# A change to a kernel

A Trainium2 kernel in Tile for eight cores. Each change is traced through the code before it is run; then its result is given, and at the end why.

## The inputs

From the reference program:

~~~python
D_MODEL = 2048
BATCH = 1
SEQ = 1024
DEPTH = 1
CHUNK = 64
EPS = 1e-6
S5_WIDTH = D_MODEL // 2
S5_GROUP = 16
S5_GROUPS = S5_WIDTH // S5_GROUP
S5_STATE = 64
S5_DT_MIN = 1e-3
S5_DT_MAX = 1e-1
RET_HEADS = 8
RET_WIDTH = D_MODEL // 2
RET_V_HEAD = RET_WIDTH // RET_HEADS
RET_QK_HEAD = RET_V_HEAD // 2
RET_QK = RET_HEADS * RET_QK_HEAD
ROPE_BASE = 10000.0
COL_SIZES = (S5_WIDTH, S5_WIDTH, RET_QK, RET_QK, RET_WIDTH, RET_WIDTH, D_MODEL, D_MODEL)
IN_COLS = 2 * S5_WIDTH + 2 * RET_QK + 2 * RET_WIDTH + 2 * D_MODEL
SPLIT_IDX = (S5_WIDTH,
             2 * S5_WIDTH,
             2 * S5_WIDTH + RET_QK,
             2 * S5_WIDTH + 2 * RET_QK,
             2 * S5_WIDTH + 2 * RET_QK + RET_WIDTH,
             2 * S5_WIDTH + 2 * RET_QK + 2 * RET_WIDTH,
             2 * S5_WIDTH + 2 * RET_QK + 2 * RET_WIDTH + D_MODEL)
kernel_name = "hybrid_s5_retention_gated_block"
_drawn_inputs = setup_float32
def setup_float32(seed: int = 0) -> dict:
    key = jax.random.key(0)
    ks = jax.random.split(key, 20)
    f32 = jnp.float32
    nrm = lambda k, s: jax.random.normal(k, s, f32)
    x = nrm(ks[0], (BATCH, SEQ, D_MODEL))
    norm_pre = 1.0 + 0.01 * nrm(ks[1], (DEPTH, D_MODEL))
    w_in = nrm(ks[2], (DEPTH, D_MODEL, IN_COLS)) * D_MODEL ** -0.5
    lam_re = -0.5 + 0.01 * nrm(ks[3], (DEPTH, S5_GROUPS, S5_STATE))
    lam_im = (math.pi * jnp.arange(S5_STATE, dtype=f32))[None, None, :] + 0.01 * nrm(ks[4], (DEPTH, S5_GROUPS, S5_STATE))
    log_step = jax.random.uniform(ks[5], (DEPTH, S5_GROUPS), f32, math.log(S5_DT_MIN), math.log(S5_DT_MAX))
    s5_b_re = nrm(ks[6], (DEPTH, S5_GROUPS, S5_STATE, S5_GROUP)) * (2 * S5_GROUP) ** -0.5
    s5_b_im = nrm(ks[7], (DEPTH, S5_GROUPS, S5_STATE, S5_GROUP)) * (2 * S5_GROUP) ** -0.5
    s5_c_re = nrm(ks[8], (DEPTH, S5_GROUPS, S5_GROUP, S5_STATE)) * (2 * S5_STATE) ** -0.5
    s5_c_im = nrm(ks[9], (DEPTH, S5_GROUPS, S5_GROUP, S5_STATE)) * (2 * S5_STATE) ** -0.5
    s5_d = nrm(ks[10], (DEPTH, S5_WIDTH))
    w_glu = nrm(ks[11], (DEPTH, S5_WIDTH, S5_WIDTH)) * S5_WIDTH ** -0.5
    b_glu = 0.01 * nrm(ks[12], (DEPTH, S5_WIDTH))
    w_proj_s5 = nrm(ks[13], (DEPTH, S5_WIDTH, D_MODEL)) * S5_WIDTH ** -0.5
    w_proj_ret = nrm(ks[14], (DEPTH, RET_WIDTH, D_MODEL)) * RET_WIDTH ** -0.5
    w_out = nrm(ks[15], (DEPTH, D_MODEL, D_MODEL)) * D_MODEL ** -0.5
    norm_post = 1.0 + 0.01 * nrm(ks[16], (DEPTH, D_MODEL))
    return {"x": x, "norm_pre": norm_pre, "w_in": w_in, "lam_re": lam_re, "lam_im": lam_im,
            "log_step": log_step, "s5_b_re": s5_b_re, "s5_b_im": s5_b_im, "s5_c_re": s5_c_re,
            "s5_c_im": s5_c_im, "s5_d": s5_d, "w_glu": w_glu, "b_glu": b_glu,
            "w_proj_s5": w_proj_s5, "w_proj_ret": w_proj_ret, "w_out": w_out, "norm_post": norm_post}
def setup_float32(seed=0):
    import zlib
    import numpy as np
    out = dict(_drawn_inputs(seed))
    spreads = {}
    factors = {'norm_pre': 10.707,
     'lam_re': 64.0,
     'lam_im': 17.397,
     'log_step': 18.164,
     's5_b_re': 34.561,
     's5_b_im': 33.483,
     's5_c_re': 34.828,
     's5_c_im': 35.524,
     'b_glu': 28.37,
     'norm_post': 46.858}
    for name, (base, spread) in spreads.items():
        noise = np.random.default_rng([zlib.crc32(name.encode()), seed]).standard_normal(out[name].shape)
        drawn = base * np.exp(spread * noise) if base else spread * noise
        out[name] = __import__('jax').numpy.asarray(drawn.astype(out[name].dtype))
    for name, factor in factors.items():
        out[name] = (out[name] * factor).astype(out[name].dtype)
    return out
def setup_inputs():
    return {k: jnp.asarray(v).astype(jnp.bfloat16) for k, v in setup_float32(0).items()}
~~~

## The kernel

This version passes the check below. Parts that the changes do not touch are left out, as marked.

~~~python
import math
import numpy as np
import ml_dtypes
import concourse.bass as bass
from concourse import mybir
from concourse.libnrt import CoreAddress, get_dma_mask_from_physical
from concourse.replica_groups import logical_to_physical_core_id
BF = mybir.dt.bfloat16
F32 = mybir.dt.float32
AF = mybir.ActivationFunctionType
OP = mybir.AluOpType
AX = mybir.AxisListType
G8 = [list(range(8))]
CORES = ("core_a", "core_b", "hbm")
EPS = 1e-6
MAGIC = 12582912.0
TWO_PI = 2.0 * math.pi
C1 = 6.28125
C2 = float(np.float32(TWO_PI - 6.28125))
C3 = float(TWO_PI - 6.28125 - C2)
INV2PI = 1.0 / TWO_PI
KV = list(range(9)) + list(range(7, -1, -1))
NK = len(KV)
def input_shard_spec():
    return {
        "lam_re": (None, CORES, None),
        "lam_im": (None, CORES, None),
        "log_step": (None, CORES),
        "s5_b_re": (None, CORES, None, None),
        "s5_b_im": (None, CORES, None, None),
        "s5_c_re": (None, CORES, None, None),
        "s5_c_im": (None, CORES, None, None),
        "s5_d": (None, CORES),
        "w_glu": (None, None, CORES),
        "b_glu": (None, CORES),
        "w_proj_s5": (None, None, CORES),
        "w_proj_ret": (None, None, CORES),
        "w_out": (None, None, CORES),
        "norm_post": (None, CORES),
    }
def _consts():
    p = np.arange(128)
    cb = np.zeros((128, 2432), np.float32)
    cb[:, 0:128] = np.eye(128)
    perm = np.zeros((128, 128))
    for base in (0, 64):
        for d in range(32):
            perm[base + d + 32, base + d] = -1.0
            perm[base + d, base + d + 32] = 1.0
    cb[:, 128:256] = perm
    cb[:, 256:384] = 1.0 / 128.0
    inv = 10000.0 ** (-np.arange(0, 64, 2, dtype=np.float64) / 64)
    ang = inv[(p % 32)][:, None] * np.arange(1024)[None, :]
    sc = np.where(p < 64, 1.0, 0.125)[:, None]
    cb[:, 384:1408] = np.cos(ang) * sc
    cb[:, 1408:2432] = np.sin(ang) * sc
    g = np.log1p(-np.exp2(-5.0 - np.arange(8)))
    i = np.arange(128)
    hb = np.zeros((8, 128, 256), np.float32)
    same = (i[:, None] // 64) == (i[None, :] // 64)
    dist = np.abs(i[:, None] - i[None, :])
    keep = same | (i[:, None] < i[None, :])
    for h in range(8):
        hb[h, :, 0:128] = np.where(keep, np.exp(dist * g[h]), 0.0)
        hb[h, :, 128:256] = np.exp((i + 1.0) * g[h])[None, :]
    hf = np.zeros((8, 128, 2), np.float32)
    for h in range(8):
        hf[h, :, 0] = np.exp((127.0 - i) * g[h])
        hf[h, :, 1] = np.exp(128.0 * g[h])
    cf = np.zeros((128, 4 + NK + 128), np.float32)
    cf[:, 0] = np.where(p < 64, math.pi / 2, 0.0)
    cf[:, 1] = np.where(p < 64, 0.0, -math.pi / 2)
    cf[:, 2] = np.where(p < 64, 1.0, -1.0)
    cf[:, 3] = EPS
    cf[:, 4:4 + NK] = np.array(KV)[None, :]
    cf[:, 4 + NK:] = np.arange(128)[None, :]
    bf = ml_dtypes.bfloat16
    return cb.astype(bf), hb.astype(bf), hf, cf
def kernel(tc, ins, outs):
    nc = tc.nc
    out = outs[0]
    cb_np, hb_np, hf_np, cf_np = _consts()
    cb_d = nc.inline_tensor(cb_np, name="cst_common")
    hb_d = nc.inline_tensor(hb_np, name="cst_head_b")
    hf_d = nc.inline_tensor(hf_np, name="cst_head_f")
    cf_d = nc.inline_tensor(cf_np, name="cst_f")
    sy, sc, ve, gp, te = nc.sync, nc.scalar, nc.vector, nc.gpsimd, nc.tensor
    with tc.sbuf_pool(name="sb", bufs=1) as sb, tc.psum_pool(name="ps", bufs=8) as pp:
        cnt = [0]
        TAGS = dict(
            w4=(5, "w_u w_qk w_v w_zs w_zr w_glu w_ps w_pr w_o0 w_o1"),
            w8=(4, "w_gs w_gr g_all0 g_all1 m_all0 m_all1"),
            hT=(4, "hT0 hT1 hT2 hT3 m_all2 m_all3 fa_c fa_d"),
            s4=(7, "bb x_my h_my hT_my ta tb argc kc ct_t st_t vv vt wv ort st trig x_res fa0 fa1 fa2 fa3"),
            s2=(8, "kth kzz kph kphr ktmp snk mt junk2 bba uT qk u2 gT zs_s zr_s qs_ k0 qx pm stb osq gsig kzt cw sw"),
            s1=(3, "c_s m0 m1 m2 m3 m4"),
            s1b=(4, "gm f0 f1 f2 f3 f4 ft jk"),
            pz=(5, "qj p_w pj_w kt zr yr ys"),
        )
        tag_of = {n: (t, b) for t, (b, ns) in TAGS.items() for n in ns.split()}
        def S(shape, dt, name):
            cnt[0] += 1
            if name in tag_of:
                t, b = tag_of[name]
                return sb.tile(shape, dt, name="%s_%d" % (name, cnt[0]), tag=t, bufs=b)
            return sb.tile(shape, dt, name=name)
        def bank(dt=F32):
            cnt[0] += 1
            return pp.tile([128, 512] if dt == F32 else [128, 1024], dt, name="b%d" % cnt[0], tag="bank")
        def after(inst, prev):
            tc.add_manual_dep(inst.ins, prev.ins.name, mybir.DependencyInfo(mybir.DependencyClass.Sync, mybir.DependencyReason.DATA), reason="load order")
            return inst
        with tc.manual_schedule(engines={mybir.EngineType.PE, mybir.EngineType.Activation, mybir.EngineType.DVE, mybir.EngineType.SP, mybir.EngineType.Pool}):
            pid = sy.partition_id()
            x_my = S([128, 2048], BF, "x_my")
            for n in range(2):
                sy.dma_start(out=x_my[:, n * 1024:(n + 1) * 1024], in_=ins["x"][0, bass.ds(pid * 128, 128), n * 1024:(n + 1) * 1024])
            warm = S([128, 2], F32, "warm")
            ve.memset(warm[:], 1.0)
            sc.activation(out=warm[:, 1:2], in_=warm[:, 0:1], func=AF.Sqrt)
            cb = S([128, 384], BF, "cb")
            sy.dma_start(out=cb[:], in_=cb_d[:, 0:384])
            ident, perm, ones = cb[:, 0:128], cb[:, 128:256], cb[:, 256:384]
            npre = S([16, 128], BF, "npre")
            sy.dma_start(out=npre[:], in_=ins["norm_pre"][0].rearrange("(k p) -> k p", p=128))
            cf = S([128, 4 + NK + 128], F32, "cf")
            sy.dma_start(out=cf[:], in_=cf_d[:])
            lamn = S([8, 4, 64], BF, "lamn")
            lsb = S([128, 8], BF, "lsb")
            sc.dma_start(out=lamn[:, 0, :], in_=ins["lam_re"][0])
            sc.dma_start(out=lamn[:, 2, :], in_=ins["lam_im"][0])
            sc.dma_start(out=lsb[:], in_=ins["log_step"][0:1, :].broadcast_to([128, 8]))
            cn = S([128, 4, 64], BF, "cn")
            sc.dma_start(out=cn[:, 0, :], in_=ins["s5_c_re"][0].rearrange("g h p -> (g h) p"))
            sc.dma_start(out=cn[:, 2, :], in_=ins["s5_c_im"][0].rearrange("g h p -> (g h) p"))
            w = ins["w_in"][0].rearrange("(k p) c -> p k c", p=128)
            w_u = S([128, 16, 128], BF, "w_u")
            w_qk = S([128, 16, 128], BF, "w_qk")
            w_v = S([128, 16, 128], BF, "w_v")
            def load_a(k0_, k1_, dep=None):
                ks = slice(k0_, k1_)
                for t, c, off, width in ((w_u, 0, 0, 128), (w_qk, 0, 2048, 64), (w_qk, 64, 2560, 64), (w_v, 0, 3072, 128)):
                    d = sy.dma_start(out=t[:, ks, c:c + width], in_=w[:, ks, bass.ds(pid * width + off, width)])
                    if dep is not None:
                        after(d, dep)
            load_a(0, 4)
            load_a(4, 8)
            bre = S([128, 8, 16], BF, "bre")
            bim = S([128, 8, 16], BF, "bim")
            for t, nm in ((bre, "s5_b_re"), (bim, "s5_b_im")):
                for hf_ in (0, 64):
                    sy.dma_start(out=t[hf_:hf_ + 64], in_=ins[nm][0].rearrange("g p h -> p g h"))
            def wcols(name, off, width, dep=None):
                t = S([128, 16, width], BF, name)
                d = sy.dma_start(out=t[:], in_=w[:, :, bass.ds(pid * width + off, width)])
                if dep is not None:
                    after(d, dep)
                return t
            eps = cf[:, 3:4]
            junk2 = S([128, 1024], BF, "junk2")
            junk = S([128, 1024], BF, "junk2")
            ssq = S([128, 4], F32, "ssq")
            for n in range(2):
                c0 = n * 1024
                sc.activation(out=junk[:, n * 512:(n + 1) * 512], in_=x_my[:, c0:c0 + 512], func=AF.Square, accum_out=ssq[:, n:n + 1])
                ve.scalar_tensor_tensor(out=junk2[:, n * 512:(n + 1) * 512], in0=x_my[:, c0 + 512:c0 + 1024], scalar=1.0, in1=x_my[:, c0 + 512:c0 + 1024],
                                        op0=OP.mult, op1=OP.mult, accum_out=ssq[:, 2 + n:3 + n])
            npT = bank(BF)
            te.transpose(out=npT[:, 0:16], in_=npre[:], identity=ident[0:16, 0:16])
            rst = S([128, 3], F32, "rst")
            ve.tensor_reduce(out=rst[:, 0:1], in_=ssq[:], axis=AX.X, op=OP.add)
            gpre = S([128, 16], F32, "gpre")
            ve.tensor_copy(out=gpre[:], in_=npT[:, 0:16])
            sc.activation(out=rst[:, 1:2], in_=rst[:, 0:1], func=AF.Sqrt, bias=eps, scale=1.0 / 2048)
            ve.reciprocal(out=rst[:, 2:3], in_=rst[:, 1:2])
            h_my = S([128, 2048], BF, "h_my")
# ... lines 177 to 182 left out
            PIECES = ((0, 2), (2, 4), (4, 8), (8, 12), (12, 16))
            NP = len(PIECES)
            def scale_h(eng, c0, c1):
                if eng is sc:
                    sc.activation(out=h_my[:, c0:c1], in_=x_my[:, c0:c1], func=AF.Copy, scale=rst[:, 2:3])
                else:
                    ve.tensor_scalar(out=h_my[:, c0:c1], in0=x_my[:, c0:c1], scalar1=rst[:, 2:3], scalar2=None, op0=OP.mult)
            scale_h(ve, 0, 512)
            scale_h(sc, 1024, 1536)
            scale_h(ve, 512, 1024)
            scale_h(sc, 1536, 2048)
            cc_cm = tc.collective(replica_groups=G8, shared_outs=[t[:] for t in hTq + g_all + yr_all + ys_all], sems=NP + 7)
            cc = cc_cm.__enter__()
            evac = []
            tb_ = []
            for (k0_, k1_) in PIECES:
                nk = k1_ - k0_
                pb = bank(BF)
                for k in range(k0_, k1_):
                    te.transpose(out=pb[:, (k - k0_) * 128:(k - k0_ + 1) * 128], in_=h_my[:, k * 128:(k + 1) * 128], identity=ident)
# ... lines 203 to 206 left out
                for k in range(k0_, k1_):
                    inc += cc.remote_dma_broadcast_einops(
                        hk(k).rearrange("p (r t) -> p r t", r=8), hT_my[:, k, :],
                        remote_sem=cc.sems[len(evac) - 1], repeat="R p f -> S p R f",
                        local_sem=cc.sems[NP + 6])
                tb_.append(inc)
            for i, (k0_, k1_) in enumerate(PIECES):
                cc.wait_inc(cc.sems[i], tb_[i], acquire=[hTq[k0_ // 4][:, k0_ % 4:(k0_ % 4) + k1_ - k0_, :]])
            load_a(8, 12, evac[4])
            load_a(12, 16, evac[4])
            def gather(slot, dst, src):
                i = cc.remote_dma_broadcast_einops(dst, src, remote_sem=cc.sems[NP + slot], repeat="R p f -> S p R f")
                cc.wait_inc(cc.sems[NP + slot], i, acquire=[dst])
            w_zs = wcols("w_zs", 1024, 128, evac[4])
            dsk = S([16, 128], BF, "dsk")
# ... lines 222 to 224 left out
            hb = S([128, 256], BF, "hb")
            hf = S([128, 2], F32, "hf")
            sy.dma_start(out=hb[:], in_=hb_d[bass.ds(pid, 1)].rearrange("o p c -> (o p) c"))
            sy.dma_start(out=hf[:], in_=hf_d[bass.ds(pid, 1)].rearrange("o p c -> (o p) c"))
            dmask, xi = hb[:, 0:128], hb[:, 128:256]
            zeta, g128 = hf[:, 0:1], hf[:, 1:2]
            trig = S([128, 2048], BF, "trig")
            sy.dma_start(out=trig[:], in_=cb_d[:, 384:2432])
            cos_t, sin_t = trig[:, 0:1024], trig[:, 1024:2048]
            w_zr = wcols("w_zr", 4096, 128)
            w_gs = wcols("w_gs", 5120, 256)
            w_gr = wcols("w_gr", 7168, 256)
            kt = S([128, 8, 128], BF, "kt")
            gp.memset(kt[:], 0.0)
            ub = [bank(), bank()]
            qb = [bank(), bank()]
            vb = [bank(), bank()]
            def group_a(k):
                for j in range(8):
                    te.matmul(ub[j // 4][:, (j % 4) * 128:(j % 4 + 1) * 128],
                              lhsT=hk(k).rearrange("p (c j) -> p c j", j=8)[:, :, j], rhs=w_u[:, k, :],
                              start=(k == 0 and j % 4 == 0), stop=(k == 15), skip_group_check=True)
                for n in range(2):
                    te.matmul(qb[n][:], lhsT=w_qk[:, k, :], rhs=hk(k)[:, n * 512:(n + 1) * 512], start=(k == 0), stop=(k == 15))
                for t in range(8):
                    te.matmul(vb[t // 4][:, (t % 4) * 128:(t % 4 + 1) * 128],
                              lhsT=hk(k)[:, t * 128:(t + 1) * 128], rhs=w_v[:, k, :],
                              start=(k == 0 and t % 4 == 0), stop=(k == 15), skip_group_check=True)
            ve.tensor_copy(out=lamn[:].rearrange("g (a b) p -> g a b p", b=2)[:, :, 1, :], in_=lamn[:].rearrange("g (a b) p -> g a b p", b=2)[:, :, 0, :])
            ve.tensor_copy(out=cn[:].rearrange("g (a b) p -> g a b p", b=2)[:, :, 1, :], in_=cn[:].rearrange("g (a b) p -> g a b p", b=2)[:, :, 0, :])
            lamT = bank(BF)
            te.transpose(out=lamT[:, 0:8], in_=lamn[:, 0:2, :].rearrange("g i p -> g (i p)"), identity=ident[0:8, 0:8])
            te.transpose(out=lamT[:, 8:16], in_=lamn[:, 2:4, :].rearrange("g i p -> g (i p)"), identity=ident[0:8, 0:8])
            cT = bank(BF)
            te.transpose(out=cT[:, 0:128], in_=cn[:, 0:2, :].rearrange("g i p -> g (i p)"), identity=ident)
            te.transpose(out=cT[:, 128:256], in_=cn[:, 2:4, :].rearrange("g i p -> g (i p)"), identity=ident)
            for k in range(16):
                group_a(k)
            c_s = S([128, 2, 8, 16], F32, "c_s")
            ve.tensor_scalar(out=c_s[:].rearrange("p a g h -> p (a g h)"), in0=cT[:, 0:256], scalar1=cf[:, 2:3], scalar2=None, op0=OP.mult)
            lam = S([128, 16], F32, "lam")
            ve.tensor_copy(out=lam[:], in_=lamT[:, 0:16])
            lr, li = lam[:, 0:8], lam[:, 8:16]
            sm = S([128, 24, 8], F32, "sm")
            smn = [0]
            def small():
                smn[0] += 1
                return sm[:, smn[0] - 1, :]
# ... lines 273 to 276 left out
            ve.tensor_tensor(out=ang, in0=li, in1=step, op=OP.mult)
            def reduce_angle(dst, src, tmp, terms, eng=ve):
                eng.tensor_scalar(out=tmp, in0=src, scalar1=INV2PI, scalar2=MAGIC, op0=OP.mult, op1=OP.add)
                ve.tensor_scalar(out=tmp, in0=tmp, scalar1=-MAGIC, scalar2=None, op0=OP.add)
                cur = src
                for c in terms:
                    ve.scalar_tensor_tensor(out=dst, in0=tmp, scalar=-c, in1=cur, op0=OP.mult, op1=OP.add)
                    cur = dst
                ve.tensor_scalar(out=dst, in0=dst, scalar1=3.1415925, scalar2=-3.1415925, op0=OP.min, op1=OP.max)
# ... lines 286 to 289 left out
            reduce_angle(th8, t8s, small(), (C1, C2))
            argc = S([128, 1024], F32, "argc")
            kc = S([128, 1024], F32, "kc")
            ct_t = S([128, 8, 128], F32, "ct_t")
            st_t = S([128, 8, 128], F32, "st_t")
            gp.tensor_tensor(out=argc[:].rearrange("p (g c) -> p g c", g=8), in0=th8.unsqueeze(2).broadcast_to([128, 8, 128]),
                             in1=cf[:, 4 + NK:].unsqueeze(1).broadcast_to([128, 8, 128]), op=OP.mult)
            gp.tensor_scalar(out=kc[:], in0=argc[:], scalar1=INV2PI, scalar2=MAGIC, op0=OP.mult, op1=OP.add)
            gp.tensor_scalar(out=kc[:], in0=kc[:], scalar1=-MAGIC, scalar2=-TWO_PI, op0=OP.add, op1=OP.mult)
            gp.tensor_tensor(out=argc[:], in0=argc[:], in1=kc[:], op=OP.add)
            f3 = lambda t: t[:].rearrange("p g c -> p (g c)")
            kv = cf[:, 4:4 + NK]
            kvb = kv.unsqueeze(1).broadcast_to([128, 8, NK])
# ... lines 303 to 317 left out
            sn, sh, s2 = small(), small(), small()
            sc.activation(out=sn, in_=th, func=AF.Sin)
            sc.activation(out=sh, in_=th, func=AF.Sin, scale=0.5)
            snk = S([128, 2, 8, NK], F32, "snk")
            sc.activation(out=snk[:], in_=kphr[:], func=AF.Sin)
            r8 = mag[:, :, 8]
            sc.activation(out=f3(st_t), in_=argc[:], func=AF.Sin, scale=1.0 - 1e-5)
            sc.activation(out=kc[:], in_=argc[:], func=AF.Sin, scale=0.5)
            e_t = S([128, 2, 8, NK], F32, "e_t")
            ve.tensor_tensor(out=e_t[:], in0=snk[:], in1=mag[:].unsqueeze(1).broadcast_to([128, 2, 8, NK]), op=OP.mult)
            E1, E2 = e_t[:, 0], e_t[:, 1]
            em, om = small(), small()
            ve.tensor_scalar(out=om, in0=tn, scalar1=-1.0, scalar2=1.0, op0=OP.mult, op1=OP.add)
            ve.reciprocal(out=om, in_=om)
            ve.scalar_tensor_tensor(out=em, in0=tn, scalar=2.0, in1=om, op0=OP.mult, op1=OP.mult)
# ... lines 333 to 365 left out
            ve.tensor_copy(out=bbs[64:128], in_=bbi[64:128])
            def outer(dst, a0, e0, a1, e1, ks, nk, op):
                ta = S([128, 8, nk, 16], F32, "ta")
                tb = S([128, 8, nk, 16], F32, "tb")
                sh4 = [128, 8, nk, 16]
                ve.tensor_tensor(out=ta[:], in0=a0.unsqueeze(2).broadcast_to(sh4), in1=e0[:, :, ks:ks + nk].unsqueeze(3).broadcast_to(sh4), op=OP.mult)
                gp.tensor_tensor(out=tb[:], in0=a1.unsqueeze(2).broadcast_to(sh4), in1=e1[:, :, ks:ks + nk].unsqueeze(3).broadcast_to(sh4), op=OP.mult)
                f4 = lambda t: t[:].rearrange("p g k h -> p (g k h)")
                if op == "sub":
                    ve.tensor_tensor(out=f4(dst), in0=f4(ta), in1=f4(tb), op=OP.subtract)
                else:
                    ve.scalar_tensor_tensor(out=f4(dst), in0=f4(ta), scalar=-1.0, in1=f4(tb), op0=OP.mult, op1=OP.subtract)
            bba = S([128, 8, 8, 16], BF, "bba")
            outer(bba, bbr, E1, bbi, E2, 9, 8, "sub")
            ve.tensor_tensor(out=kc[:], in0=kc[:], in1=kc[:], op=OP.mult)
            ve.tensor_scalar(out=f3(ct_t), in0=kc[:], scalar1=-2.0, scalar2=1.0, op0=OP.mult, op1=OP.add)
            cab = S([128, 8, 9, 16], BF, "cab")
            outer(cab, c_s[:, 0], E1, c_s[:, 1], E2, 0, 9, "sub")
            qj = S([128, 8, 8, 16], BF, "qj")
            outer(qj, c_s[:, 0], E2, c_s[:, 1], E1, 1, 8, "negadd")
            def evac_a():
                uT = S([128, 8, 8, 16], BF, "uT")
                for n in range(2):
                    sc.copy(out=uT[:, :, n * 4:(n + 1) * 4, :].rearrange("p g j h -> p j g h"),
                            in_=ub[n][:].rearrange("p (j g h) -> p j g h", j=4, g=8))
                qk = S([128, 1024], BF, "qk")
                v_sb = S([128, 8, 128], BF, "v_sb")
                for n in range(2):
                    ve.tensor_copy(out=qk[:, n * 512:(n + 1) * 512], in_=qb[n][:])
                    sc.copy(out=v_sb[:, n * 4:(n + 1) * 4, :].rearrange("p t e -> p (t e)"), in_=vb[n][:])
                return uT, qk, v_sb
            uT, qk, v_sb = evac_a()
            def proj_unit(wt, c0, n):
                b = bank()
                for k in range(16):
                    te.matmul(b[:], lhsT=wt[:, k, c0:c0 + 128], rhs=hk(k)[:, n * 512:(n + 1) * 512], start=(k == 0), stop=(k == 15))
                return b
# ... lines 403 to 405 left out
            zrg = S([128, 1024], BF, "zr_s")
            def silu_unit(wt, t, sg_, n):
                b = proj_unit(wt, 0, n)
                r = slice(n * 512, (n + 1) * 512)
                sc.activation(out=sg_[:, r], in_=b[:], func=AF.Sigmoid)
                ve.tensor_tensor(out=t[:, r], in0=b[:], in1=sg_[:, r], op=OP.mult)
            sg = S([128, 2, 2, 1024], BF, "sg")
            def gate_unit(M, a, n):
                b = proj_unit((w_gs, w_gr)[a], M * 128, n)
                sc.activation(out=sg[:, M, a, n * 512:(n + 1) * 512], in_=b[:], func=AF.Sigmoid)
# ... lines 416 to 530 left out
            for n in range(2):
                ob = bank()
                for t4 in range(4):
# ... lines 534 to 536 left out
                    if t:
                        te.matmul(o, lhsT=stb[:, t, :], rhs=qx[:, t, :], start=False, stop=True, skip_group_check=True)
                obs.append(ob)
            gb = bank(BF)
            gate_b = proj_unit(w_gs, 0, 0)
            for t in range(8):
                te.transpose(out=gb[:, t * 128:(t + 1) * 128], in_=gT[:, t].rearrange("p g h -> p (g h)"), identity=ident)
            cc.wait_inc(cc.sems[NP + 6], 16 * gp.remote_dma_broadcast_local_sem_inc, acquire_for_writing=[hT_my[:]], block_collective=True)
            g_my = S([128, 1024], BF, "g_my")
            for n in range(2):
                ve.tensor_copy(out=g_my[:, n * 512:(n + 1) * 512].rearrange("p (c t) -> p t c", t=8),
                               in_=gb[:].rearrange("p (t c) -> p t c", t=8)[:, :, n * 64:(n + 1) * 64])
                gather(n, g_all[n][:], g_my[:, n * 512:(n + 1) * 512])
            for n in range(2):
                sc.activation(out=osq[:, n * 512:(n + 1) * 512], in_=obs[n][:], func=AF.Square)
# ... lines 552 to 564 left out
            w_glu = S([128, 8, 128], BF, "w_glu")
            sy.dma_start(out=w_glu[:], in_=ins["w_glu"][0].rearrange("(k p) c -> p k c", p=128))
            w_ps = S([128, 8, 256], BF, "w_ps")
            sy.dma_start(out=w_ps[:], in_=ins["w_proj_s5"][0].rearrange("(k p) c -> p k c", p=128))
            w_pr = S([128, 8, 256], BF, "w_pr")
            sy.dma_start(out=w_pr[:], in_=ins["w_proj_ret"][0].rearrange("(k p) c -> p k c", p=128))
            x_res = S([128, 8, 256], BF, "x_res")
            sy.dma_start(out=x_res[:], in_=ins["x"][0].rearrange("(t p) c -> p t c", p=128)[:, :, bass.ds(pid * 256, 256)])
            gpost = S([128, 256], BF, "gpost")
            sy.dma_start(out=gpost[:], in_=ins["norm_post"][0:1, :].broadcast_to([128, 256]))
            w_o = []
            for i in range(2):
                w_o.append(S([128, 8, 256], BF, "w_o%d" % i))
                sy.dma_start(out=w_o[i][:], in_=ins["w_out"][0].rearrange("(k p) c -> p k c", p=128)[:, i * 8:(i + 1) * 8, :])
            gate_unit(1, 0, 0)
            gate_unit(0, 1, 0)
# ... lines 581 to 592 left out
            BLK = ((0, 256), (256, 256), (512, 256), (768, 128), (896, 128))
            NB = len(BLK)
            ssa = [S([128, 8, n_ // 128], F32, "ssa%d" % b) for b, (_, n_) in enumerate(BLK)]
            def open_back(m_, f_, blks):
                nt = sum(BLK[b][1] for b in blks) // 128
                cm = tc.collective(replica_groups=G8, shared_outs=[t[:] for t in m_ + f_] + [ssa[b][:] for b in blks], sems=3 * len(blks))
                c = cm.__enter__()
                sems = iter(c.sems)
                return cm, c, sems
            def route(src_logical, dst_logical, node):
                sp = logical_to_physical_core_id(src_logical, node)
                dp = logical_to_physical_core_id(dst_logical, node)
                ca = CoreAddress.from_physical(dp)
                return ca.pnc, ca.rid, get_dma_mask_from_physical(sp, dp)
            def to_root(pairs):
                s_ = next(cc_s)
                for arm in tc.SwitchCoreId([mybir.EngineType.Pool], n=128):
                    r = arm.logical % 8
                    root = arm.logical - r
                    pnc, rid, mask = route(arm.logical, root, arm.node_id_4)
                    for dst, src in pairs:
                        cc.remote_dma(dst[:, r, :], src, remote_sem=s_, pid=pnc, routing_id=rid, dma_engine_mask=mask)
                    if r == 0:
                        total = sum(bin(route(root + q, root, arm.node_id_4)[2]).count("1") for q in range(8))
                        cc.wait_inc(s_, total * len(pairs), acquire=[d for d, _ in pairs])
            def gather2(dst, src, acq):
                s_ = next(cc_s)
                i = cc.remote_dma_broadcast_einops(dst, src, remote_sem=s_, repeat="R p f -> S p R f")
                cc.wait_inc(s_, i, acquire=[acq])
            def proj(b):
                t0_, TB = BLK[b]
                h_, q0 = t0_ // 512, t0_ % 512
                m = S([128, 2, TB], BF, "m%d" % b)
                for M in range(2):
                    mb = bank()
                    for a, (wt, y) in enumerate(((w_pr, yr_all), (w_ps, ys_all))):
                        for k in range(8):
                            te.matmul(mb[:, a * TB:(a + 1) * TB], lhsT=wt[:, k, M * 128:(M + 1) * 128], rhs=y[h_][:, k, q0:q0 + TB],
                                      start=(k == 0 and a == 0), stop=(k == 7), skip_group_check=True)
                    gm = S([128, 2, TB], BF, "gm")
                    for a in range(2):
                        ve.tensor_tensor(out=gm[:, a], in0=mb[:, a * TB:(a + 1) * TB], in1=sg[:, M, 1 - a, t0_:t0_ + TB], op=OP.mult)
                    ve.tensor_tensor(out=m[:, M, :], in0=gm[:, 0], in1=gm[:, 1], op=OP.add)
                gather2(m_all[b].rearrange("p r m t -> p r (m t)"), m[:].rearrange("p m t -> p (m t)"), m_all[b])
            def final(b):
                t0_, TB = BLK[b]
                NT = TB // 128
                ob = bank()
                ss = S([128, NT], F32, "ss%d" % b)
                for t in range(NT):
                    for k in range(16):
                        te.matmul(ob[:, t * 256:(t + 1) * 256], lhsT=m_all[b][:, k // 2, k % 2, t * 128:(t + 1) * 128], rhs=w_o[k // 8][:, k % 8, :],
                                  start=(k == 0 and t == 0), stop=(k == 15), skip_group_check=True)
                    jk = S([128, 256], BF, "jk")
                    sc.activation(out=jk[:], in_=ob[:, t * 256:(t + 1) * 256], func=AF.Square, accum_out=ss[:, t:t + 1])
                gather2(ssa[b][:], ss[:], ssa[b][:])
                return ob
            def finish(b, ob):
                t0_, TB = BLK[b]
                NT = TB // 128
                rs = S([128, 3, NT], F32, "rs%d" % b)
                ve.tensor_reduce(out=rs[:, 0, :], in_=ssa[b][:].rearrange("p r t -> p t r"), axis=AX.X, op=OP.add)
                sc.activation(out=rs[:, 1, :], in_=rs[:, 0, :], func=AF.Sqrt, bias=eps, scale=1.0 / 2048)
                ve.reciprocal(out=rs[:, 2, :], in_=rs[:, 1, :])
                pairs = []
                for t in range(NT):
                    tt = t0_ // 128 + t
                    f = S([128, 256], BF, "f%d" % b)
                    ft = S([128, 256], F32, "ft")
                    ve.scalar_tensor_tensor(out=ft[:], in0=ob[:, t * 256:(t + 1) * 256], scalar=rs[:, 2, t:t + 1], in1=gpost[:], op0=OP.mult, op1=OP.mult)
                    ve.tensor_tensor(out=f[:], in0=ft[:], in1=x_res[:, tt, :], op=OP.add)
                    pairs.append((fa[tt], f[:]))
                to_root(pairs)
                for t in range(NT):
                    tt = t0_ // 128 + t
                    sy.dma_start(out=out[0, tt * 128:(tt + 1) * 128, :].rearrange("p (r c) -> p r c", r=8), in_=fa[tt])
            m01 = [S([128, 8, 2, 256], BF, "m_all%d" % b) for b in range(2)]
            f01 = [S([128, 8, 256], BF, "fa%d" % b) for b in range(4)]
            for t in f01:
                gp.memset(t[:], 0.0)
            cc_cm, cc, cc_s = open_back(m01, f01, (0, 1))
            m_all = [t[:] for t in m01]
            fa = [t[:] for t in f01]
            proj(0)
            proj(1)
# ... lines 678 to 684 left out
            gate_unit(1, 1, 1)
            cc_cm.__exit__(None, None, None)
            m2 = S([128, 8, 2, 256], BF, "m_all2")
            m3 = S([128, 2, 8, 2, 128], BF, "m_all3")
            f2 = [S([128, 2, 8, 256], BF, "fa_%s" % i) for i in "cd"]
            for t in f2:
                ve.memset(t[:], 0.0)
            cc_cm, cc, cc_s = open_back([m2, m3], f2, (2, 3, 4))
            m_all += [m2[:], m3[:, 0], m3[:, 1]]
            fa += [f2[i // 2][:, i % 2] for i in range(4)]
            proj(2)
            proj(3)
            proj(4)
            o2 = final(2)
# ... lines 699 to 705 left out
~~~

## The check

Each version is built for the chip and then run in the instruction-level simulator with its race detector on. The run must end, and the outputs must be finite and agree with the reference within bounds. A version can fail by a data race, a semaphore race, a deadlock, NaN or inf, wrong values, a read of memory that it has not written, or a refusal by the build. The simulator fills memory that was never written with NaN and refuses most reads of bytes that still belong to an earlier tile. Tile gives a tile its slot at its first write; tiles of one tag take their slots in the order in which the code first writes them, while other ready work may be reordered; a deadlock over slots is found when the kernel is built.

## Change 1, to the kernel above

~~~diff
--- before.py
+++ after.py
@@ -23,6 +23,7 @@
 NK = len(KV)
 def input_shard_spec():
     return {
+        "x": (None, CORES, None),
         "lam_re": (None, CORES, None),
         "lam_im": (None, CORES, None),
         "log_step": (None, CORES),
@@ -75,15 +76,16 @@
     cf[:, 4:4 + NK] = np.array(KV)[None, :]
     cf[:, 4 + NK:] = np.arange(128)[None, :]
     bf = ml_dtypes.bfloat16
-    return cb.astype(bf), hb.astype(bf), hf, cf
+    cbf = np.concatenate([cb[:, 0:384].astype(bf), cf.view(bf)], axis=1)
+    return cbf, cb[:, 384:].astype(bf), hb.astype(bf), hf
 def kernel(tc, ins, outs):
     nc = tc.nc
     out = outs[0]
-    cb_np, hb_np, hf_np, cf_np = _consts()
+    cb_np, tr_np, hb_np, hf_np = _consts()
     cb_d = nc.inline_tensor(cb_np, name="cst_common")
     hb_d = nc.inline_tensor(hb_np, name="cst_head_b")
     hf_d = nc.inline_tensor(hf_np, name="cst_head_f")
-    cf_d = nc.inline_tensor(cf_np, name="cst_f")
+    tr_d = nc.inline_tensor(tr_np, name="cst_trig")
     sy, sc, ve, gp, te = nc.sync, nc.scalar, nc.vector, nc.gpsimd, nc.tensor
     with tc.sbuf_pool(name="sb", bufs=1) as sb, tc.psum_pool(name="ps", bufs=8) as pp:
         cnt = [0]
@@ -93,7 +95,7 @@
             hT=(4, "hT0 hT1 hT2 hT3 m_all2 m_all3 fa_c fa_d"),
             s4=(7, "bb x_my h_my hT_my ta tb argc kc ct_t st_t vv vt wv ort st trig x_res fa0 fa1 fa2 fa3"),
             s2=(8, "kth kzz kph kphr ktmp snk mt junk2 bba uT qk u2 gT zs_s zr_s qs_ k0 qx pm stb osq gsig kzt cw sw"),
-            s1=(3, "c_s m0 m1 m2 m3 m4"),
+            s1=(3, "wm c_s m0 m1 m2 m3 m4"),
             s1b=(4, "gm f0 f1 f2 f3 f4 ft jk"),
             pz=(5, "qj p_w pj_w kt zr yr ys"),
         )
@@ -110,29 +112,23 @@
         def after(inst, prev):
             tc.add_manual_dep(inst.ins, prev.ins.name, mybir.DependencyInfo(mybir.DependencyClass.Sync, mybir.DependencyReason.DATA), reason="load order")
             return inst
+        x_my = S([128, 2048], BF, "x_my")
+        for n in range(2):
+            sy.dma_start(out=x_my[:, n * 1024:(n + 1) * 1024], in_=ins["x"][0, :, n * 1024:(n + 1) * 1024])
+        warm = S([128, 2], F32, "warm")
+        ve.memset(warm[:], 1.0)
+        sc.activation(out=warm[:, 1:2], in_=warm[:, 0:1], func=AF.Sqrt)
+        wm = S([128, 512], BF, "wm")
+        gp.memset(wm[:], 0.0)
+        NCF = 4 + NK + 128
+        cb = S([128, 384 + 2 * NCF], BF, "cb")
+        sy.dma_start(out=cb[:], in_=cb_d[:])
+        ident, perm, ones = cb[:, 0:128], cb[:, 128:256], cb[:, 256:384]
+        cf = cb[:, 384:384 + 2 * NCF].bitcast(F32)
+        npre = S([16, 128], BF, "npre")
+        sy.dma_start(out=npre[:], in_=ins["norm_pre"][0].rearrange("(k p) -> k p", p=128))
         with tc.manual_schedule(engines={mybir.EngineType.PE, mybir.EngineType.Activation, mybir.EngineType.DVE, mybir.EngineType.SP, mybir.EngineType.Pool}):
             pid = sy.partition_id()
-            x_my = S([128, 2048], BF, "x_my")
-            for n in range(2):
-                sy.dma_start(out=x_my[:, n * 1024:(n + 1) * 1024], in_=ins["x"][0, bass.ds(pid * 128, 128), n * 1024:(n + 1) * 1024])
-            warm = S([128, 2], F32, "warm")
-            ve.memset(warm[:], 1.0)
-            sc.activation(out=warm[:, 1:2], in_=warm[:, 0:1], func=AF.Sqrt)
-            cb = S([128, 384], BF, "cb")
-            sy.dma_start(out=cb[:], in_=cb_d[:, 0:384])
-            ident, perm, ones = cb[:, 0:128], cb[:, 128:256], cb[:, 256:384]
-            npre = S([16, 128], BF, "npre")
-            sy.dma_start(out=npre[:], in_=ins["norm_pre"][0].rearrange("(k p) -> k p", p=128))
-            cf = S([128, 4 + NK + 128], F32, "cf")
-            sy.dma_start(out=cf[:], in_=cf_d[:])
-            lamn = S([8, 4, 64], BF, "lamn")
-            lsb = S([128, 8], BF, "lsb")
-            sc.dma_start(out=lamn[:, 0, :], in_=ins["lam_re"][0])
-            sc.dma_start(out=lamn[:, 2, :], in_=ins["lam_im"][0])
-            sc.dma_start(out=lsb[:], in_=ins["log_step"][0:1, :].broadcast_to([128, 8]))
-            cn = S([128, 4, 64], BF, "cn")
-            sc.dma_start(out=cn[:, 0, :], in_=ins["s5_c_re"][0].rearrange("g h p -> (g h) p"))
-            sc.dma_start(out=cn[:, 2, :], in_=ins["s5_c_im"][0].rearrange("g h p -> (g h) p"))
             w = ins["w_in"][0].rearrange("(k p) c -> p k c", p=128)
             w_u = S([128, 16, 128], BF, "w_u")
             w_qk = S([128, 16, 128], BF, "w_qk")
@@ -143,19 +139,27 @@
                     d = sy.dma_start(out=t[:, ks, c:c + width], in_=w[:, ks, bass.ds(pid * width + off, width)])
                     if dep is not None:
                         after(d, dep)
+            def wcols(name, off, width, dep=None):
+                t = S([128, 16, width], BF, name)
+                d = sy.dma_start(out=t[:], in_=w[:, :, bass.ds(pid * width + off, width)])
+                if dep is not None:
+                    after(d, dep)
+                return t
             load_a(0, 4)
+            lamn = S([8, 4, 64], BF, "lamn")
+            lsb = S([128, 8], BF, "lsb")
+            sy.dma_start(out=lamn[:, 0, :], in_=ins["lam_re"][0])
+            sy.dma_start(out=lamn[:, 2, :], in_=ins["lam_im"][0])
+            sy.dma_start(out=lsb[:], in_=ins["log_step"][0:1, :].broadcast_to([128, 8]))
+            cn = S([128, 4, 64], BF, "cn")
+            sy.dma_start(out=cn[:, 0, :], in_=ins["s5_c_re"][0].rearrange("g h p -> (g h) p"))
+            sy.dma_start(out=cn[:, 2, :], in_=ins["s5_c_im"][0].rearrange("g h p -> (g h) p"))
             load_a(4, 8)
             bre = S([128, 8, 16], BF, "bre")
             bim = S([128, 8, 16], BF, "bim")
             for t, nm in ((bre, "s5_b_re"), (bim, "s5_b_im")):
                 for hf_ in (0, 64):
                     sy.dma_start(out=t[hf_:hf_ + 64], in_=ins[nm][0].rearrange("g p h -> p g h"))
-            def wcols(name, off, width, dep=None):
-                t = S([128, 16, width], BF, name)
-                d = sy.dma_start(out=t[:], in_=w[:, :, bass.ds(pid * width + off, width)])
-                if dep is not None:
-                    after(d, dep)
-                return t
             eps = cf[:, 3:4]
             junk2 = S([128, 1024], BF, "junk2")
             junk = S([128, 1024], BF, "junk2")
@@ -165,6 +169,11 @@
                 sc.activation(out=junk[:, n * 512:(n + 1) * 512], in_=x_my[:, c0:c0 + 512], func=AF.Square, accum_out=ssq[:, n:n + 1])
                 ve.scalar_tensor_tensor(out=junk2[:, n * 512:(n + 1) * 512], in0=x_my[:, c0 + 512:c0 + 1024], scalar=1.0, in1=x_my[:, c0 + 512:c0 + 1024],
                                         op0=OP.mult, op1=OP.mult, accum_out=ssq[:, 2 + n:3 + n])
+            wb = bank()
+            def warm_pe(n):
+                for _ in range(n):
+                    te.matmul(wb[:], lhsT=wm[:, 0:128], rhs=wm[:], start=True, stop=True)
+            warm_pe(8)
             npT = bank(BF)
             te.transpose(out=npT[:, 0:16], in_=npre[:], identity=ident[0:16, 0:16])
             rst = S([128, 3], F32, "rst")
@@ -191,7 +200,8 @@
             scale_h(sc, 1024, 1536)
             scale_h(ve, 512, 1024)
             scale_h(sc, 1536, 2048)
-            cc_cm = tc.collective(replica_groups=G8, shared_outs=[t[:] for t in hTq + g_all + yr_all + ys_all], sems=NP + 7)
+            x_res = S([128, 8, 256], BF, "x_res")
+            cc_cm = tc.collective(replica_groups=G8, shared_outs=[t[:] for t in hTq + g_all + yr_all + ys_all] + [x_res[:]], sems=NP + 8)
             cc = cc_cm.__enter__()
             evac = []
             tb_ = []
@@ -210,6 +220,8 @@
                         remote_sem=cc.sems[len(evac) - 1], repeat="R p f -> S p R f",
                         local_sem=cc.sems[NP + 6])
                 tb_.append(inc)
+            i = cc.remote_dma_broadcast_einops(x_res[:], x_my[:].rearrange("p (s f) -> p s f", s=8), remote_sem=cc.sems[NP + 7], rearrange="R P S F -> S P R F")
+            cc.wait_inc(cc.sems[NP + 7], i, acquire=[x_res[:]])
             for i, (k0_, k1_) in enumerate(PIECES):
                 cc.wait_inc(cc.sems[i], tb_[i], acquire=[hTq[k0_ // 4][:, k0_ % 4:(k0_ % 4) + k1_ - k0_, :]])
             load_a(8, 12, evac[4])
@@ -229,7 +241,7 @@
             dmask, xi = hb[:, 0:128], hb[:, 128:256]
             zeta, g128 = hf[:, 0:1], hf[:, 1:2]
             trig = S([128, 2048], BF, "trig")
-            sy.dma_start(out=trig[:], in_=cb_d[:, 384:2432])
+            sy.dma_start(out=trig[:], in_=tr_d[:])
             cos_t, sin_t = trig[:, 0:1024], trig[:, 1024:2048]
             w_zr = wcols("w_zr", 4096, 128)
             w_gs = wcols("w_gs", 5120, 256)
@@ -258,6 +270,7 @@
             cT = bank(BF)
             te.transpose(out=cT[:, 0:128], in_=cn[:, 0:2, :].rearrange("g i p -> g (i p)"), identity=ident)
             te.transpose(out=cT[:, 128:256], in_=cn[:, 2:4, :].rearrange("g i p -> g (i p)"), identity=ident)
+            warm_pe(3)
             for k in range(16):
                 group_a(k)
             c_s = S([128, 2, 8, 16], F32, "c_s")
@@ -290,8 +303,8 @@
             reduce_angle(th8, t8s, small(), (C1, C2))
             argc = S([128, 1024], F32, "argc")
             kc = S([128, 1024], F32, "kc")
-            ct_t = S([128, 8, 128], F32, "ct_t")
-            st_t = S([128, 8, 128], F32, "st_t")
+            ct_t = kc[:].rearrange("p (g c) -> p g c", g=8)
+            st_t = argc[:].rearrange("p (g c) -> p g c", g=8)
             gp.tensor_tensor(out=argc[:].rearrange("p (g c) -> p g c", g=8), in0=th8.unsqueeze(2).broadcast_to([128, 8, 128]),
                              in1=cf[:, 4 + NK:].unsqueeze(1).broadcast_to([128, 8, 128]), op=OP.mult)
             gp.tensor_scalar(out=kc[:], in0=argc[:], scalar1=INV2PI, scalar2=MAGIC, op0=OP.mult, op1=OP.add)
@@ -321,8 +334,8 @@
             snk = S([128, 2, 8, NK], F32, "snk")
             sc.activation(out=snk[:], in_=kphr[:], func=AF.Sin)
             r8 = mag[:, :, 8]
-            sc.activation(out=f3(st_t), in_=argc[:], func=AF.Sin, scale=1.0 - 1e-5)
             sc.activation(out=kc[:], in_=argc[:], func=AF.Sin, scale=0.5)
+            sc.activation(out=argc[:], in_=argc[:], func=AF.Sin, scale=1.0 - 1e-5)
             e_t = S([128, 2, 8, NK], F32, "e_t")
             ve.tensor_tensor(out=e_t[:], in0=snk[:], in1=mag[:].unsqueeze(1).broadcast_to([128, 2, 8, NK]), op=OP.mult)
             E1, E2 = e_t[:, 0], e_t[:, 1]
@@ -378,7 +391,7 @@
             bba = S([128, 8, 8, 16], BF, "bba")
             outer(bba, bbr, E1, bbi, E2, 9, 8, "sub")
             ve.tensor_tensor(out=kc[:], in0=kc[:], in1=kc[:], op=OP.mult)
-            ve.tensor_scalar(out=f3(ct_t), in0=kc[:], scalar1=-2.0, scalar2=1.0, op0=OP.mult, op1=OP.add)
+            ve.tensor_scalar(out=kc[:], in0=kc[:], scalar1=-2.0, scalar2=1.0, op0=OP.mult, op1=OP.add)
             cab = S([128, 8, 9, 16], BF, "cab")
             outer(cab, c_s[:, 0], E1, c_s[:, 1], E2, 0, 9, "sub")
             qj = S([128, 8, 8, 16], BF, "qj")
@@ -568,8 +581,6 @@
             sy.dma_start(out=w_ps[:], in_=ins["w_proj_s5"][0].rearrange("(k p) c -> p k c", p=128))
             w_pr = S([128, 8, 256], BF, "w_pr")
             sy.dma_start(out=w_pr[:], in_=ins["w_proj_ret"][0].rearrange("(k p) c -> p k c", p=128))
-            x_res = S([128, 8, 256], BF, "x_res")
-            sy.dma_start(out=x_res[:], in_=ins["x"][0].rearrange("(t p) c -> p t c", p=128)[:, :, bass.ds(pid * 256, 256)])
             gpost = S([128, 256], BF, "gpost")
             sy.dma_start(out=gpost[:], in_=ins["norm_post"][0:1, :].broadcast_to([128, 256]))
             w_o = []
@@ -604,9 +615,9 @@
                 dp = logical_to_physical_core_id(dst_logical, node)
                 ca = CoreAddress.from_physical(dp)
                 return ca.pnc, ca.rid, get_dma_mask_from_physical(sp, dp)
-            def to_root(pairs):
+            def to_root(pairs, t0_):
                 s_ = next(cc_s)
-                for arm in tc.SwitchCoreId([mybir.EngineType.Pool], n=128):
+                for arm in tc.SwitchCoreId([mybir.EngineType.Pool, mybir.EngineType.SP], n=128):
                     r = arm.logical % 8
                     root = arm.logical - r
                     pnc, rid, mask = route(arm.logical, root, arm.node_id_4)
@@ -615,6 +626,8 @@
                     if r == 0:
                         total = sum(bin(route(root + q, root, arm.node_id_4)[2]).count("1") for q in range(8))
                         cc.wait_inc(s_, total * len(pairs), acquire=[d for d, _ in pairs])
+                        for tt, (dst, _) in enumerate(pairs):
+                            sy.dma_start(out=out[0, t0_ + tt * 128:t0_ + (tt + 1) * 128, :].rearrange("p (r c) -> p r c", r=8), in_=dst)
             def gather2(dst, src, acq):
                 s_ = next(cc_s)
                 i = cc.remote_dma_broadcast_einops(dst, src, remote_sem=s_, repeat="R p f -> S p R f")
@@ -637,16 +650,16 @@
             def final(b):
                 t0_, TB = BLK[b]
                 NT = TB // 128
-                ob = bank()
+                obs_ = [bank() for _ in range(NT)]
                 ss = S([128, NT], F32, "ss%d" % b)
                 for t in range(NT):
                     for k in range(16):
-                        te.matmul(ob[:, t * 256:(t + 1) * 256], lhsT=m_all[b][:, k // 2, k % 2, t * 128:(t + 1) * 128], rhs=w_o[k // 8][:, k % 8, :],
-                                  start=(k == 0 and t == 0), stop=(k == 15), skip_group_check=True)
+                        te.matmul(obs_[t][:, 0:256], lhsT=m_all[b][:, k // 2, k % 2, t * 128:(t + 1) * 128], rhs=w_o[k // 8][:, k % 8, :],
+                                  start=(k == 0), stop=(k == 15))
                     jk = S([128, 256], BF, "jk")
-                    sc.activation(out=jk[:], in_=ob[:, t * 256:(t + 1) * 256], func=AF.Square, accum_out=ss[:, t:t + 1])
+                    sc.activation(out=jk[:], in_=obs_[t][:, 0:256], func=AF.Square, accum_out=ss[:, t:t + 1])
                 gather2(ssa[b][:], ss[:], ssa[b][:])
-                return ob
+                return obs_
             def finish(b, ob):
                 t0_, TB = BLK[b]
                 NT = TB // 128
@@ -659,17 +672,12 @@
                     tt = t0_ // 128 + t
                     f = S([128, 256], BF, "f%d" % b)
                     ft = S([128, 256], F32, "ft")
-                    ve.scalar_tensor_tensor(out=ft[:], in0=ob[:, t * 256:(t + 1) * 256], scalar=rs[:, 2, t:t + 1], in1=gpost[:], op0=OP.mult, op1=OP.mult)
+                    ve.scalar_tensor_tensor(out=ft[:], in0=ob[t][:, 0:256], scalar=rs[:, 2, t:t + 1], in1=gpost[:], op0=OP.mult, op1=OP.mult)
                     ve.tensor_tensor(out=f[:], in0=ft[:], in1=x_res[:, tt, :], op=OP.add)
                     pairs.append((fa[tt], f[:]))
-                to_root(pairs)
-                for t in range(NT):
-                    tt = t0_ // 128 + t
-                    sy.dma_start(out=out[0, tt * 128:(tt + 1) * 128, :].rearrange("p (r c) -> p r c", r=8), in_=fa[tt])
+                to_root(pairs, t0_)
             m01 = [S([128, 8, 2, 256], BF, "m_all%d" % b) for b in range(2)]
             f01 = [S([128, 8, 256], BF, "fa%d" % b) for b in range(4)]
-            for t in f01:
-                gp.memset(t[:], 0.0)
             cc_cm, cc, cc_s = open_back(m01, f01, (0, 1))
             m_all = [t[:] for t in m01]
             fa = [t[:] for t in f01]
@@ -687,11 +695,10 @@
             m2 = S([128, 8, 2, 256], BF, "m_all2")
             m3 = S([128, 2, 8, 2, 128], BF, "m_all3")
             f2 = [S([128, 2, 8, 256], BF, "fa_%s" % i) for i in "cd"]
-            for t in f2:
-                ve.memset(t[:], 0.0)
             cc_cm, cc, cc_s = open_back([m2, m3], f2, (2, 3, 4))
             m_all += [m2[:], m3[:, 0], m3[:, 1]]
             fa += [f2[i // 2][:, i % 2] for i in range(4)]
+            sc.activation(out=warm[:, 1:2], in_=warm[:, 0:1], func=AF.Sqrt)
             proj(2)
             proj(3)
             proj(4)
~~~

### Trace

1. The hunks in order.
- The spec shards `x`. `_consts` packs `cf` behind `cb`, and trig gets its own tensor.
- `wm` joins tag s1. Early loads and memsets move ahead of `manual_schedule`; `lamn`, `lsb` and `cn` go to SP.
- `warm_pe` adds PSUM bank `wb`.
- `x_res` moves from a late DMA to a broadcast from `x_my`, with sem NP+7 and tag s4.
- `ct_t` and `st_t` become views of `kc` and `argc`; the two Sin calls swap.
- `to_root` takes in the output DMA and SP. `final` uses one bank per t. The memsets of `fa*` go. A Sqrt is added.

2. Sharding: axis 1 of `x` is 1024, so eight cores get 128 rows. `ins["x"][0, :, ...]` equals the former `pid * 128` rows. The only other printed reader, the late `x_res` load, is removed.

3. Constants: `cf` is 4+17+128 = 149 fp32, which is 298 bf16. `cb` is 384+298 = 682 wide, matching `384 + 2 * NCF`. `cf` starts at byte 768, a multiple of 4, so the alignment that the Trainium skill asks of an operand holds. The trig source is 2432-384 = 2048 columns, the width of `trig`.

4. Does `x_res` receive the right values? Core R holds rows R*128+p and sends `x_my[p, s, f]`. `"R P S F -> S P R F"` puts at core S `x_res[p, R, f] = x[R*128+p, S*256+f]`. The former load gave the same with t = R. `sems=NP + 8` covers index NP+7, used once. Values agree.

5. In-place trig: `kc` = sin(argc/2) is taken before `argc` is overwritten by its own Sin; both are on ACT, with Tile tracking the read before the write. Later `kc` = 1-2*kc², the cosine. Same formulas as before.

6. PSUM: `wb` is first written at `warm_pe(8)` and last at `warm_pe(3)`, before `group_a`. At `group_a`, `lamT`, `cT` and six banks make 8, so `wb` must be free. Its last users are PE matmuls already earlier in the stream, nothing reads it, so it frees. `final` holds 2, 2, 2, 1, 1 banks for the five blocks. Finals 2, 3 and 4 together hold 4 of 8; the order of finals 0 and 1 is partly left out.

7. Tag s1: `wm` slot 0, `c_s` 1, `m0` 2, `m1` 0, `m2` 1, `m3` 2, `m4` 0. All are 1 KiB. `wm` is last read before `group_a`, and `m3` comes after `cc_cm.__exit__`. Closes.

8. The `fa` tiles: before, every core ran the output DMA, so non-root cores needed zeros. Now the read `in_=dst` stands under `if r == 0`, after `cc.wait_inc(..., acquire=...)`, and the root gets all eight slices `dst[:, r, :]`. `t0_ + tt * 128` for block 1 gives 256 and 384. No unwritten read there.

9. Tag s4 has 7 slots of 4 KiB, and `x_res` is now first written near the start and read until the last `finish`. Is there still a slot for everyone? Old order first: `x_my`, `h_my`, `hT_my`, `trig`, `argc`, `kc`, `st_t` fill seven. `x_my` and `h_my` free after the scaling and transposes. `hT_my` stays until `acquire_for_writing=[hT_my[:]]`, much later. `trig` is loaded before `argc`, and its rotary tables serve `qk`, which is made in `evac_a` after the outers. `argc` frees after its Sin reads. At `outer(bba, ...)` the holders were `hT_my`, `trig`, `kc`, `st_t`, leaving three slots, for `bb`, `ta` and `tb`: exactly seven if `bb` is live.

10. New order: `x_my`, `h_my`, `x_res`, `hT_my`, `trig`, `argc`, `kc`. `argc` now is `st_t` and `kc` is `ct_t`, so neither frees before the scan. At `outer(bba, ...)` the holders are `hT_my`, `x_res`, `trig`, `argc`, `kc`: five. Two slots remain, those of `x_my` and `h_my`. `ta` and `tb` need both at once, since the final subtract reads both. A live `bb` makes eight.

11. Is `bb` live at that call? Its creation is in left-out lines 333 to 365. The names `bbr` and `bbi` are used right after; neither of them has a tag, while `bb` has a 4 KiB one, which suits a block holding those fp32 pieces of 512 bytes each. `outer(bba, bbr, E1, bbi, E2, ...)` reads them beside `ta` and `tb`. If they are views of `bb`, `tb` waits for a slot. `hT_my` is released only after the wait that follows the S5 transposes of `gT`, downstream of `bba`; `x_res` at the end; `argc` and `kc` after the scan; `bb` after `tb`'s product. That closes a cycle.

12. Does the in-place trick pay for `x_res`? It removes a separate `st_t` slot, but the old code freed `argc` in exchange, so the count at the outer does not fall. The later stage (`vv`, `vt`, `wv`, left out) has the same extra holder.

13. `x_my` also has a longer life: its broadcast reads it without the `local_sem` that `hT_my` had. The printed lines do not show when that read is released. If it is held to the collective's exit, only one slot remains and `bb` alone blocks `ta`.

14. The new SP arm: only the root arm issues SP DMAs, and the Pool `wait_inc` is ordered before them by Tile's tracking of `dst`. Arms of differing length already existed on Pool. This is a lesser risk.

15. Weighing: values, constants, PSUM and s1 hold. The forecast is a slot deadlock on s4 at the first outer product, found at build, on every schedule if `bb` backs `bbr` and `bbi`. The left-out lines keep that short of certain; a pass would rest on `bb` being dead by then, with `x_my`'s slot freed by its send.

Verdict before the run: it deadlocks (chance of passing: 38 in 100).

### Result

The version deadlocked.

~~~text
concourse.bass_interp.DeadlockException: Deadlock detected!
Tile tb_74_650 (needed by I-652, InstTensorTensor from kernel.py::385) is waiting for a slot of tag 's4' of pool 'sb' (bufs=7); all of that tag's slots are held by argc_60_587, bb_70_638, hT_my_22_166, kc_61_588, ta_73_649, trig_44_252, x_res_33_181.
If the tiles on a line above must be live at the same time, raise bufs= for their tag or give some of them another tag.
Core 0, ins I-653, InstTensorTensor from kernel.py::388 deadlocked waiting for instruction I-652, InstTensorTensor from kernel.py::385 to complete in instruction I-653
Core 0, ins I-654, InstTensorTensor from kernel.py::393 deadlocked waiting for instruction I-653, InstTensorTensor from kernel.py::388 to start in instruction I-654
Core 0, ins I-655, InstTensorScalarPtr from kernel.py::394 deadlocked waiting for instruction I-654, InstTensorTensor from kernel.py::393 to complete in instruction I-655
Core 0, ins I-659, InstTensorTensor from kernel.py::384 deadlocked waiting for instruction I-652, InstTensorTensor from kernel.py::385 to start in instruction I-659
Core 0, ins I-659, InstTensorTensor from kernel.py::384 deadlocked waiting for instruction I-655, InstTensorScalarPtr from kernel.py::394 to start in instruction I-659
Core 0, ins I-660, InstTensorTensor from kernel.py::385 deadlocked waiting for instruction I-659, InstTensorTensor from kernel.py::384 to start in instruction I-660
Core 0, ins I-660, InstTensorTensor from kernel.py::385 deadlocked waiting for instruction I-652, InstTensorTensor from kernel.py::385 to start in instruction I-660
Core 0, ins I-661, InstTensorTensor from kernel.py::388 deadlocked waiting for instruction I-659, InstTensorTensor from kernel.py::384 to complete in instruction I-661
Core 0, ins I-661, InstTensorTensor from kernel.py::388 deadlocked waiting for instruction I-660, InstTensorTensor from kernel.py::385 to complete in instruction I-661
[cut]
~~~

## Trying a fix

Steps 9 to 11 of the trace found this fault. The message's `tb_74_650` waits while `argc_60_587`, `bb_70_638`, `hT_my_22_166`, `kc_61_588`, `ta_73_649`, `trig_44_252` and `x_res_33_181` fill all seven slots of `s4`; the early `x_res` is the added holder. A repair supplies an eighth slot.

~~~diff
--- before.py
+++ after.py
@@ -94,5 +94,5 @@
             w8=(4, "w_gs w_gr g_all0 g_all1 m_all0 m_all1"),
             hT=(4, "hT0 hT1 hT2 hT3 m_all2 m_all3 fa_c fa_d"),
-            s4=(7, "bb x_my h_my hT_my ta tb argc kc ct_t st_t vv vt wv ort st trig x_res fa0 fa1 fa2 fa3"),
+            s4=(8, "bb x_my h_my hT_my ta tb argc kc ct_t st_t vv vt wv ort st trig x_res fa0 fa1 fa2 fa3"),
             s2=(8, "kth kzz kph kphr ktmp snk mt junk2 bba uT qk u2 gT zs_s zr_s qs_ k0 qx pm stb osq gsig kzt cw sw"),
             s1=(3, "wm c_s m0 m1 m2 m3 m4"),
~~~

With `x_res` in one slot, seven remain for the tiles that closed before; `argc` and `kc` last no longer than `argc` then `st_t`, and `kc` then `ct_t`, did. The list of holders shows `x_my` already released. The slot adds 4 KiB per partition, and with the left-out tiles the total may pass the roughly 208 KiB usable. The root arm's SP reads and the `fa` tiles without memset are untested behind the deadlock. A pass is somewhat likelier than not. Chance of passing: 62 in 100.

The patched version was refused by the build.

~~~text
ValueError: Not enough space for pool "sb" with 211.59375 kb per partition, max_allocated=0 in MemoryType.SB. There was 207.8740234375 kb per partition left
Pool allocated at kernel.py:90
~~~

### A second try, on top of the first

The run shows that the first try fell short on space. Eight `s4` slots bring pool `sb` to 211.59375 kb, and 207.8740234375 kb are left. One slot is 4 KiB, so seven make 207.59375 kb: no further 4 KiB fits. A repair can house one long-lived holder in a slot that already exists. `hT_my` is 16 * 128 bf16, 4 KiB, exactly a `w4` slot. Tag `w4` would then first write `w_u`, `w_qk`, `w_v`, `hT_my`, `w_zs`; `w_zr` waits for `w_u`, last read in `group_a`, and no printed load after `w_zr` feeds `group_a`. The five later weights are written after the wait that acquires `hT_my` for writing. In `s4`, `x_res` then takes the place `hT_my` had, and the outer product holds seven. Moving `bb` alone would leave the scan one slot short of its old room.

~~~diff
--- before.py
+++ after.py
@@ -91,8 +91,8 @@
         cnt = [0]
         TAGS = dict(
-            w4=(5, "w_u w_qk w_v w_zs w_zr w_glu w_ps w_pr w_o0 w_o1"),
+            w4=(5, "w_u w_qk w_v hT_my w_zs w_zr w_glu w_ps w_pr w_o0 w_o1"),
             w8=(4, "w_gs w_gr g_all0 g_all1 m_all0 m_all1"),
             hT=(4, "hT0 hT1 hT2 hT3 m_all2 m_all3 fa_c fa_d"),
-            s4=(8, "bb x_my h_my hT_my ta tb argc kc ct_t st_t vv vt wv ort st trig x_res fa0 fa1 fa2 fa3"),
+            s4=(7, "bb x_my h_my ta tb argc kc ct_t st_t vv vt wv ort st trig x_res fa0 fa1 fa2 fa3"),
             s2=(8, "kth kzz kph kphr ktmp snk mt junk2 bba uT qk u2 gT zs_s zr_s qs_ k0 qx pm stb osq gsig kzt cw sw"),
             s1=(3, "wm c_s m0 m1 m2 m3 m4"),
~~~

The space total returns to 207.59375 kb, under the limit. At the outer product `x_res`, `trig`, `argc`, `kc`, `bb`, `ta` and `tb` fill seven slots, as many as exist, and the scan keeps its former count. The new risk is `w4`: SP now stalls at `w_zr` until `group_a` ends, and `w_o1` needs the slots of `hT_my`, `w_zs` and `w_zr` all released. Both close in program order. Faults behind the deadlock, in the broadcast or the root arm, remain possible. Chance of passing: 73 in 100.

The patched version passed the check.

The pass confirms that the deadlock is gone and the pool fits; no chip ran it. It cures the fault, giving up the `w_zr` load, and SP work behind it, before `group_a` ends. "The slot adds 4 KiB per partition" and "One slot is 4 KiB" are false: `ta` at `nk` = 9 makes a slot 4608 bytes, so seven slots total 207.09375 kb, not "207.59375". The shape of `hT_my` and the scan's counts, that for `bb` moved alone included, were guessed from left-out lines.

## Why change 1 failed

The rule that decides the case: a tag's live tiles may not outnumber its slots, and a release must not stand behind the tile that needs it. The sends of `hT_my` are declared finished only after the transposes of `gT`, later in the code than `tb`. Before the change, `x_res` was first written after that point, which left room at the first `outer`. A second rule showed in the runs: all tags together must also fit the partition.

On a chip. The build stops while the instructions are being ordered, so no program exists and nothing reaches a chip.

The trace in hindsight. Steps 9 to 11 decided it. Step 11 rested on left-out lines for a live `bb`; `bb_70_638` in the list settles that. Step 13's doubt is settled too: `x_my` is not among the holders, so its slot had been released by then. These details of the trace are false, and none bears on the count of slots. Step 7 says that all tiles of s1 are 1 KiB, but `m3` and `m4` are `[128, 2, 128]` in bf16, which is 512 bytes; they fit because a slot has the size of its tag's largest tile. Step 9 gives the slots of s4 as 4 KiB, but `ta` and `tb` of the outer with `nk` = 9 hold 1152 fp32 values, which is 4608 bytes; this did bear on the space of the tries. Step 14 speaks of a Pool `wait_inc` ordered before the SP DMAs, but without `block_collective=True` that call executes nothing: it declares the count, and the SP reads of `dst` wait for it themselves. The missing `fa` memsets and the SP arm stay unchanged in the patched version, which passed the check; step 14 named the arm as a lesser risk and it did not fail there.

To carry over. When a tile of a shared tag is first written much earlier, list every holder of that tag at the tightest point, including send sources freed only by a later `acquire_for_writing`, and compare the count with `bufs`. Before raising `bufs`, size the slot by the tag's largest tile and add up the pool.
